# A change to a kernel

A Trainium2 kernel in raw Bass. Each change is traced through the code before it is run; then its result is given, and at the end why.

## The inputs

From the reference program:

~~~python
D_MODEL = 1024
BATCH = 1
SEQ = 256
DEPTH = 2
MIX_WIDTH = D_MODEL
GM_HEADS = 4
GM_WIDTH = MIX_WIDTH // 2
GM_HEAD_DIM = GM_WIDTH // GM_HEADS
GM_CHUNK = 128
GLA_HEADS = 4
GLA_WIDTH = MIX_WIDTH - GM_WIDTH
GLA_DV = GLA_WIDTH // GLA_HEADS
GLA_KEY_WIDTH = GLA_WIDTH // 2
GLA_DK = GLA_KEY_WIDTH // GLA_HEADS
GLA_GATE_RANK = 16
GLA_TAU = 16.0
GLA_CHUNK = 64
IN_COLS = 2 * GM_WIDTH + 2 * GLA_KEY_WIDTH + 2 * GLA_WIDTH + GLA_GATE_RANK
D_FF = 2816
N_EXPERTS = 8
TOP_K = 2
D_FF_EXPERT = 3584
N_DENSE = (DEPTH + 1) // 2
N_MOE = DEPTH // 2
LN_EPS = 1e-5
RMS_EPS = 1e-6
DEEPNORM_ALPHA = (2 * DEPTH) ** 0.25
DEEPNORM_BETA = (8 * DEPTH) ** -0.25
GRID_W = 64
HEAD_DIM = 64
A_HEADS = 8
A_KV_HEADS = 2
B_HEADS = 8
B_KV_HEADS = 2
C_HEADS = D_MODEL // HEAD_DIM
Q_BLOCK = 128
WINDOW = 128
NA_KH = 8
NA_KW = 16
MEM_TOKENS = 256
MEM_HEADS = 4
MEM_HEAD_DIM = D_MODEL // MEM_HEADS
D_FF_2 = 256 * ((8 * D_MODEL // 3 + 255) // 256)
ROPE_THETA = 10000.0
N_ODD = DEPTH // 2
def setup_inputs(seed=0):
    out = dict(first_inputs(seed))
    for name, value in second_inputs(seed + 1).items():
        if name != "x":
            out[name + "_2"] = value
    return out
def setup_inputs(seed=0):
    import zlib
    import numpy as np
    out = dict(_drawn_inputs(seed))
    spreads = {}
    factors = {'gm_ln_b': 8.0,
     'gla_ba': 4.957,
     'ab_q_gain_2': 8.0,
     'ab_k_gain_2': 8.0,
     'ab_sink_2': 8.0,
     'c_rpb_2': 8.0}
    for name, (base, spread) in spreads.items():
        noise = np.random.default_rng([zlib.crc32(name.encode()), seed]).standard_normal(out[name].shape)
        drawn = base * np.exp(spread * noise) if base else spread * noise
        out[name] = __import__('jax').numpy.asarray(drawn.astype(out[name].dtype))
    for name, factor in factors.items():
        out[name] = (out[name] * factor).astype(out[name].dtype)
    return out
~~~

## The kernel

This version passes the check below. Parts that the changes do not touch are left out, as marked.

~~~python
import numpy as np
import concourse.bass as bass
from concourse import mybir
P = 128
F32 = mybir.dt.float32
F32R = mybir.dt.float32r
ALU = mybir.AluOpType
ACT = mybir.ActivationFunctionType
AX = mybir.AxisListType
T = 256
TT = T // P
D = 1024
# ... lines 13 to 24 left out
HD = 64
# ... lines 26 to 38 left out
AHEAD = 4
CONST = {}
def build_constants():
    cols = []
    def add(name, a):
        a = np.asarray(a, np.float32).reshape(P, -1)
        start = sum(c.shape[1] for c in cols)
        CONST[name] = (start, a.shape[1])
        cols.append(a)
    eye = np.eye(P, dtype=np.float32)
    add("identity", eye)
# ... lines 50 to 64 left out
    add("slot_number", np.tile(np.arange(P), (P, 1)))
    e = np.arange(N_EXP)
    add("earlier_expert", np.tile((e[None, :] < e[:, None]).astype(np.float32).reshape(1, -1), (P, 1)))
    return np.concatenate(cols, axis=1)
CONST_ARRAY = build_constants()
class Steps:
    def __init__(self, nc, name, counted, by=1):
        self.sem = nc.alloc_semaphore(name)
        self.known = counted.get(name, {})
        self.made = {}
        self.value = 0
        self.by = by
    def step(self, *keys):
        self.value += self.by
        for key in keys:
            assert key not in self.made, key
            self.made[key] = self.value
        return self.sem, self.by
    def same(self, key, made):
        self.made[key] = self.made[made]
    def at(self, *key):
        if self.known:
            return self.sem, self.known[key]
        return self.sem, 1
class Queue:
    def __init__(self, eng):
        self.eng = eng
        self.passed = {}
    def wait_ge(self, sem, value):
        if self.passed.get(sem, 0) < value:
            self.passed[sem] = value
            self.eng.wait_ge(sem, value)
class Program:
    def __init__(self, nc, a, out, counted):
        self.nc, self.a, self.out = nc, a, out
        self.pe, self.act, self.dve = Queue(nc.tensor), Queue(nc.scalar), Queue(nc.vector)
        self.pool, self.sp = Queue(nc.gpsimd), Queue(nc.sync)
        self.all_steps = {}
        self.counted = counted
        self.t = self.steps("tensor_results")
        self.rounded = self.steps("weights_rounded")
        self.s = self.steps("scalar_results")
        self.split = self.steps("weights_split")
# ... lines 108 to 114 stand in the diff
        self.norm_g_landed = self.steps("norm_gain_landed", 16)
        self.gain_landed = self.steps("gains_landed", 16)
        self.stored = self.steps("stores", 16)
        self.place_memory()
        self.plan_slots()
    def steps(self, name, by=1):
        self.all_steps[name] = made = Steps(self.nc, name, self.counted, by)
        return made
    def place_memory(self):
        nc = self.nc
        base = (nc.sbuf_base + 31) // 32 * 32
        at = [base]
        def put(name, shape, dt=F32):
            words = int(np.prod(shape[1:]))
            offset = at[0]
            at[0] += (words * 4 + 31) // 32 * 32
            return nc.alloc_sbuf_tensor_at(name, shape, dt, offset=offset)
        def over(name, shape, dt, offset):
            return nc.alloc_sbuf_tensor_at(name, shape, dt, offset=offset)
        x_at = at[0]
        self.x_hi = put("x_hi", [P, KT, T], F32R)
        self.x_lo = put("x_lo", [P, KT, T], F32R)
        self.rows = put("x_rows", [P, TT, D])
        gain_at = at[0]
        self.gain = put("gain_bias", [P, 2, D])
        self.consts = put("consts", [P, CONST_ARRAY.shape[1]])
        self.params = put("param_rows", [P, P])
        self.cols = put("param_cols", [P, P])
        self.pickT = put("pickT", [P, TT, P], F32R)
        self.stats = put("stats", [P, TT, 2, 6])
        self.mv = put("mean_var", [P, TT, 2])
        self.rstd = put("rstd", [P, TT])
        self.minus_half = put("minus_half", [P, 32])
        small_at = at[0]
        self.small = put("small", [P, 512])
        self.place = put("slot_of_token", [P, TT, N_EXP])
        self.chosen = put("chosen", [P, TT, N_EXP])
        self.slot_gate = put("slot_gate", [P, 1])
        self.overflow = put("overflow", [P, 1], mybir.dt.int32)
        self.biggest = put("largest_count", [P, 1])
        self.sink = put("sink", [P, 8])
        self.gains = put("gains", [P, 2, HD])
        self.gates = put("gates", [P, TT, N_EXP])
# ... lines 158 to 239 left out
    def const(self, name):
        start, n = CONST[name]
        return self.consts[:, start:start + n]
    def plan_slots(self):
# ... lines 244 to 255 left out
        self.ring = Ring(self, self.landed, self.rounded, self.split)
        self.first_loads = {}
        for st, stage in enumerate(self.stages):
# ... lines 259 to 284 left out
        self.ring.place([st for st, stage in enumerate(self.stages) if stage[0] in ("gla", "ab", "c", "mem")])
    def plan_attention(self, st, blocks, wo, last_head):
        n = 2 * len(blocks)
        self.ring.square_blocks(st, [(w, c, kh) for w, c in blocks + [(wo, 0), (wo, 512)] for kh in range(2)])
# ... lines 289 to 295 left out
class Ring:
    def __init__(self, p, landed, rounded, split):
        self.p, self.landed, self.rounded, self.split = p, landed, rounded, split
        self.names, self.load, self.frees = [], {}, []
        self.slot, self.before = {}, {}
# ... lines 301 to 303 left out
    def square_blocks(self, st, blocks):
        for n, (w, col, kh) in enumerate(blocks):
            src = w[kh * 512:(kh + 1) * 512, col:col + 512].rearrange("(k p) n -> p k n", p=P)
            self.add((st, n), [("whole", src)])
# ... lines 308 to 312 left out
    def down(self, st, q, w_down, row):
        self.add((st, "down", q), [("rows", w_down[row:row + FC, 0:D].rearrange("(j p) n -> p j n", p=P))])
# ... lines 315 to 323 left out
        for k, (q, tt) in enumerate(order):
# ... lines 325 to 344 left out
    def place(self, mixers, slots=range(RING)):
# ... lines 346 to 348 left out
        for name in self.names:
            while True:
# ... lines 351 to 356 left out
                if holder is None:
                    free.append((self.slot[what], ("used", what)))
                else:
                    free.append((what, holder))
            self.slot[name], self.before[name] = free.pop(0)
        for what, holder in coming:
            assert holder is not None or what in self.slot
    def fetch(self, *names):
        p = self.p
        for name in names:
            i = self.slot[name]
            raw = p.raw[i]
            if self.before[name] is not None:
                p.sp.wait_ge(*p.t.at(*self.before[name]))
            views = {
                "whole": raw[:, :].rearrange("p (k n) -> p k n", k=4),
                "gate": raw[:, :].rearrange("p (k m n) -> p k m n", k=4, m=2)[:, :, 0, :],
                "up": raw[:, :].rearrange("p (k m n) -> p k m n", k=4, m=2)[:, :, 1, :],
                "rows": raw[:, :].rearrange("p (j n) -> p j n", j=2),
            }
            for view, src in self.load[name]:
                p.nc.sync.dma_start(views[view], src).then_inc(*self.landed[i].step((name, view)))
    def round(self, *names):
        p = self.p
        for name in names:
            i = self.slot[name]
            p.act.wait_ge(*self.landed[i].at(name, self.load[name][-1][0]))
            p.nc.scalar.activation(p.part_hi[i][:, :], p.raw[i][:, :], ACT.Copy).then_inc(*self.rounded.step((name,)))
    def subtract(self, *names):
        p = self.p
        for name in names:
            i = self.slot[name]
# ... lines 389 to 391 left out
    def ready(self, name):
        self.p.pe.wait_ge(*self.split.at(name))
        i = self.slot[name]
# ... lines 395 to 399 left out
def pe_turn_block(p, src, bank, *key):
    nc = p.nc
    for k in range(4):
        mm = nc.tensor.transpose(p.bank[bank][:, k * P:(k + 1) * P], src[:, k * P:(k + 1) * P], p.const("identity"))
    mm.then_inc(*p.t.step(key))
def pe_turn_rows(p, st, tt):
    p.pe.wait_ge(*p.v.at("rows", st, tt))
    for half in range(2):
        pe_turn_block(p, p.rows[:, tt, half * 512:(half + 1) * 512], 2 * tt + half, "rows_turned", st, 2 * tt + half)
# ... lines 409 to 415 left out
def pe_rows_block(p, st, n, tt, bank, hi, lo, name, x=False, between=None):
    pe = p.pe
    for kh in range(2):
        slot = (st, n + kh)
        w_hi, w_lo = p.ring.ready(slot)
        if x:
            pe.wait_ge(*p.v.at("x", st, 2 * tt + kh))
        mm = pe_four(p, p.bank[bank][:, :], hi, lo, kh, tt, w_hi, w_lo, kh == 0, kh == 1)
        if kh == 0:
            if tt == 1:
                mm.then_inc(*p.t.step(("used", slot)))
            if between is not None:
                between()
    if tt == 1:
        mm.then_inc(*p.t.step((name, st, n, tt), ("used", slot)))
    else:
        mm.then_inc(*p.t.step((name, st, n, tt)))
def pe_transposed(p, st, n, banks, hi, lo, name):
    for kh in range(2):
        slot = (st, n + kh)
        w_hi, w_lo = p.ring.ready(slot)
        for b in range(2):
            for m in (2 * b, 2 * b + 1):
                for k in range(4):
                    kk = kh * 4 + k
                    w = slice(k * 512 + m * P, k * 512 + (m + 1) * P)
                    mm = product(p.nc, p.bank[banks[b]][:, (m % 2) * T:(m % 2 + 1) * T], w_hi[:, w], w_lo[:, w],
                                 hi[:, kk, :], lo[:, kk, :], start=(kk == 0 and m % 2 == 0), stop=(kk == KT - 1))
        if kh == 0:
            mm.then_inc(*p.t.step(("used", slot)))
        else:
            mm.then_inc(*p.t.step((name, st, n), ("used", slot)))
def pe_out_part(p, st, n, tt, half, kh, hi, lo):
    slot = (st, n)
    w_hi, w_lo = p.ring.ready(slot)
    mm = pe_four(p, p.bank[2 * tt + half][:, :], hi, lo, kh, tt, w_hi, w_lo, kh == 0, kh == 1)
    made = []
    if tt == 1:
        made.append(("used", slot))
    if kh == 1:
        made.append(("acc", st, tt, half))
    if made:
        mm.then_inc(*p.t.step(*made))
def pe_out_projection(p, st, n, hi, lo):
    following = p.stages[st + 1][0]
    for tt in range(TT):
        for half in range(2):
            for kh in range(2):
                if tt == 1 and half == 1 and kh == 1 and following != "mem":
                    pe_turn_rows(p, st, 0)
                pe_out_part(p, st, n + 2 * half + kh, tt, half, kh, hi, lo)
        if tt == 0 and following == "mem":
# ... lines 468 to 479 stand in the diff
    mm.then_inc(*p.t.step(("columns",)))
    p.pe.wait_ge(*p.v.at("columns"))
def pe_ffn_up(p, st, k, q, tt, kh):
    slot = (st, "up", q, kh)
    w_hi, w_lo = p.ring.ready(slot)
    p.pe.wait_ge(*p.v.at("x", st, 2 * tt + kh))
    mm = pe_four(p, p.bank[4 + k % 2][:, :], p.x_hi, p.x_lo, kh, tt, w_hi, w_lo, kh == 0, kh == 1)
    made = []
    if kh == 1:
        made.append(("up", st, k))
    if tt == 1:
        made.append(("used", slot))
    if made:
        mm.then_inc(*p.t.step(*made))
def pe_ffn_turn(p, st, k):
    pe = p.pe
    pe.wait_ge(*p.v.at("h", st, k))
    if k >= 2:
        pe.wait_ge(*p.v.at("hT", st, k - 2))
    for j in range(2):
        mm = p.nc.tensor.transpose(p.bank[6 + k % 2][:, j * P:(j + 1) * P], p.h[k % 2][:, j * P:(j + 1) * P], p.const("identity"))
    mm.then_inc(*p.t.step(("h_turned", st, k)))
def pe_ffn_down(p, st, k, q, tt):
    slot = (st, "down", q)
    w_hi, w_lo = p.ring.ready(slot)
    p.pe.wait_ge(*p.v.at("hT", st, k))
    for j in range(2):
        for half in range(2):
            cols = slice(j * D + half * 512, j * D + (half + 1) * 512)
            mm = product(p.nc, p.bank[2 * tt + half][:, :], p.hT_hi[k % 2][:, j, :], p.hT_lo[k % 2][:, j, :],
                         w_hi[:, cols], w_lo[:, cols], start=(q == 0 and j == 0), stop=(q == NFF - 1 and j == 1))
    made = [("down", st, k)]
    if q == NFF - 1:
        made += [("acc", st, tt, 0), ("acc", st, tt, 1)]
    if tt == 1:
        made.append(("used", slot))
    mm.then_inc(*p.t.step(*made))
def pe_ffn(p, st):
    order = ffn_order()
    for k, (q, tt) in enumerate(order):
        if k >= 2:
            p.pe.wait_ge(*p.v.at("h", st, k - 2))
        pe_ffn_up(p, st, k, q, tt, 0)
        if k:
            pe_ffn_turn(p, st, k - 1)
        if k == 1 and st:
            pe_turn_rows(p, st - 1, 1)
        pe_ffn_up(p, st, k, q, tt, 1)
        if k:
            pe_ffn_down(p, st, k - 1, *order[k - 1])
    k = len(order) - 1
    pe_ffn_turn(p, st, k)
    if st + 1 < len(p.stages):
        pe_turn_rows(p, st, 0)
    pe_ffn_down(p, st, k, *order[k])
def pe_gla(p, st, layer):
    pe, nc, g = p.pe, p.nc, p.gla
# ... lines 537 to 542 stand in the diff
    pe_rows_block(p, st, 2, 1, 7, p.x_hi, p.x_lo, "vg")
    pe.wait_ge(*p.v.at("a_parts", st))
    for k in range(KT):
        mm = product(nc, p.bank[2][0:GLA_RANK, 0:T], g["a_hi"][:, k, :], g["a_lo"][:, k, :],
                     p.x_hi[:, k, :], p.x_lo[:, k, :], start=(k == 0), stop=(k == KT - 1))
    mm.then_inc(*p.t.step(("a_low_rank", st)))
    if st == 0:
        pe_columns(p)
    pe.wait_ge(*p.v.at("a_low_rank", st))
    pe.wait_ge(*p.small_landed[st].at("gm_b"))
    for dt in range(2):
        mm = nc.tensor.matmul(p.bank[3][:, dt * T:(dt + 1) * T], g["wa2"][:, dt * P:(dt + 1) * P], p.small[0:GLA_RANK, 0:T],
                              start=True, stop=True, skip_group_check=True)
    mm.then_inc(*p.t.step(("z", st)))
    pe_transposed(p, st, 4, [0, 1], p.x_hi, p.x_lo, "qk")
    for tt in range(TT):
        pe.wait_ge(*p.s.at(("u", "vg")[tt], st, 0))
        pe_rows_block(p, st, 6, tt, 4 + tt, p.x_hi, p.x_lo, "v")
    pe.wait_ge(*p.v.at("k_for_chunk", st))
    for jt in range(TT):
        for dt in range(2):
            out = p.bank[2 * jt + dt][:, :].rearrange("p (h i) -> p h i", h=2)
            for c in range(2 * jt, NCH):
                i = slice(c * GLA_CHUNK, (c + 1) * GLA_CHUNK)
                mm = nc.tensor.matmul(out[:, :, i], g["k_for_chunk"][:, c, dt, jt * P:(jt + 1) * P], g["q_heads"][:, dt, :, i],
                                      start=True, stop=True, skip_group_check=True)
    mm.then_inc(*p.t.step(("scores", st)))
    pe.wait_ge(*p.g.at("ws_masked", st))
    pe.wait_ge(*p.s.at("u", st, 1))
    for h in range(GM_HEADS):
        mm = nc.tensor.transpose(p.bank[6][:, h * P:(h + 1) * P], g["ws"][:, h, :], p.const("identity"))
    mm.then_inc(*p.t.step(("ws_turned", st)))
    def gating():
        pe.wait_ge(*p.s.at("wsT", st))
        pe.wait_ge(*p.g.at("v_normed", st, 1))
        for tt in range(TT):
            for h in range(GM_HEADS):
                mm = nc.tensor.matmul(p.bank[tt][:, h * P:(h + 1) * P], g["wsT"][:, h, :],
                                      g["vg"][:, tt, h * P:(h + 1) * P], start=True, stop=True, skip_group_check=True)
        mm.then_inc(*p.t.step(("gating", st)))
    def turn_cat(half, banks):
        for tt in range(TT):
            pe.wait_ge(*p.v.at("cat", st, half, tt))
            src = g["silu_g"] if half else g["u"]
            pe_turn_block(p, src[:, tt, :], banks[tt], "cat_turned", st, half, tt)
    pe.wait_ge(*p.s.at("vg", st, 1))
    pe_rows_block(p, st, 8, 0, 7, p.x_hi, p.x_lo, "g")
    pe.wait_ge(*p.s.at("v", st, 1))
    pe.wait_ge(*p.g.at("scores_masked", st, 1))
    for tt in range(TT):
# ... lines 593 to 599 left out
    pe_rows_block(p, st, 8, 1, 6, p.x_hi, p.x_lo, "g")
# ... lines 601 to 629 left out
def pe_turn_p(p, st, i, prob):
# ... lines 631 to 635 left out
    for qt in range(TT):
        for kt in range(TT):
            mm = nc.tensor.transpose(p.bank[b][:, kt * T + qt * P:kt * T + (qt + 1) * P],
                                     prob[i % 3][:, qt, kt * P:(kt + 1) * P], p.const("identity"))
    mm.then_inc(*p.t.step(("p_turned", st, i)))
def pe_weigh(p, st, i, hd, pT, after):
    pe, nc = p.pe, p.nc
    b, rows, parts = hd["out"]
# ... lines 644 to 646 left out
    for j in range(parts):
        for kt in range(TT):
            mm = nc.tensor.matmul(p.bank[b][rows, j * T:(j + 1) * T], hd["v"](kt, j), pT[i % 2][:, kt, :],
# ... lines 650 to 666 left out
def pe_turn_heads(p, st, kind, tile, b):
    pe, nc = p.pe, p.nc
    for tt in range(TT):
        pe.wait_ge(*p.v.at("rotated", st, kind, tt))
    for tt in range(TT):
        mm = nc.tensor.transpose(p.bank[b][:, tt * P:(tt + 1) * P],
                                 p.ab["rot"][:, tt, 2 * tile:2 * tile + 2, :].rearrange("p h d -> p (h d)"),
                                 p.const("identity"))
    mm.then_inc(*p.t.step(("heads_turned", st, kind, tile)))
def pe_ab(p, st):
# ... lines 677 to 679 left out
    pe_rows_block(p, st, 0, 0, 4, p.x_hi, p.x_lo, "proj", x=True)
    pe_rows_block(p, st, 2, 0, 5, p.x_hi, p.x_lo, "proj", between=second_rows)
    pe_rows_block(p, st, 0, 1, 6, p.x_hi, p.x_lo, "proj", x=True)
    pe_rows_block(p, st, 2, 1, 7, p.x_hi, p.x_lo, "proj")
    pe_rows_block(p, st, 4, 0, 0, p.x_hi, p.x_lo, "proj")
    pe_rows_block(p, st, 4, 1, 1, p.x_hi, p.x_lo, "proj")
# ... lines 686 to 701 left out
def pe_c(p, st):
# ... lines 703 to 705 left out
    pe_rows_block(p, st, 0, 0, 4, p.x_hi, p.x_lo, "v_att", x=True)
    pe_rows_block(p, st, 2, 0, 5, p.x_hi, p.x_lo, "v_att", between=second_rows)
    pe_rows_block(p, st, 0, 1, 6, p.x_hi, p.x_lo, "v_att", x=True)
    pe_rows_block(p, st, 2, 1, 7, p.x_hi, p.x_lo, "v_att")
    pe_transposed(p, st, 4, [0, 1], p.x_hi, p.x_lo, "qT")
    pe_transposed(p, st, 6, [2, 3], p.x_hi, p.x_lo, "qT")
    pe.wait_ge(*p.s.at("v_att", st, 1, 0))
    pe_transposed(p, st, 8, [4, 5], p.x_hi, p.x_lo, "kT")
    pe.wait_ge(*p.s.at("v_att", st, 1, 1))
    pe_transposed(p, st, 10, [6, 7], p.x_hi, p.x_lo, "kT")
    pe_attention(p, st, c_heads(p, st), [g["p0"], g["p1"], g["p2"]], [g["pT0"], g["pT1"]], {})
    pe_out_projection(p, st, 12, g["cat_hi"], g["cat_lo"])
def pe_mem(p, st):
# ... lines 719 to 723 left out
    for tt in range(TT):
        pe.wait_ge(*p.s.at("kT", st, 0, tt))
        pe_rows_block(p, st, 4, tt, 4 + tt, p.mem_hi, p.mem_lo, "v_att")
    pe_turn_rows(p, st - 1, 1)
    for tt in range(TT):
        pe.wait_ge(*p.s.at("kT", st, 1, tt))
        pe_rows_block(p, st, 6, tt, 6 + tt, p.mem_hi, p.mem_lo, "v_att")
    for n in range(4):
        pe.wait_ge(*p.v.at("x", st, n))
    for half in range(2):
        pe_transposed(p, st, 8 + 2 * half, [2 * half, 2 * half + 1], p.x_hi, p.x_lo, "qT")
    pe_attention(p, st, mem_heads(p, st), [g["p0"], g["p1"], g["p2"]], [g["pT0"], g["pT1"]], {})
    pe_out_projection(p, st, 12, g["cat_hi"], g["cat_lo"])
def pe_router(p, st):
# ... lines 738 to 742 left out
    for k in range(KT):
        mm = product(nc, p.bank[4][0:E, 0:T], p.router_hi[:, k, :], p.router_lo[:, k, :],
                     p.x_hi[:, k, :], p.x_lo[:, k, :], start=(k == 0), stop=(k == KT - 1))
    mm.then_inc(*p.t.step(("router",)))
    pe.wait_ge(*p.v.at("logitT"))
    for tt in range(TT):
        mm = nc.tensor.transpose(p.bank[5][:, tt * P:(tt + 1) * P], p.logitT[:, tt * P:(tt + 1) * P], p.const("identity"))
# ... lines 750 to 767 left out
        for tt in range(TT):
# ... lines 769 to 775 left out
    for tt in range(TT):
# ... lines 777 to 779 left out
def pe_expert_up(p, st, q):
# ... lines 781 to 785 left out
    for kh in range(2):
        slot = (st, "up", q, kh)
        w_hi, w_lo = p.ring.ready(slot)
# ... lines 789 to 793 left out
        if kh == 0:
            mm.then_inc(*p.t.step(("used", slot)))
    mm.then_inc(*p.t.step(("up", q), ("used", slot)))
def pe_expert_turn(p, q):
# ... lines 798 to 806 left out
    for j in range(2):
        mm = nc.tensor.transpose(p.bank[bank][:, j * P:(j + 1) * P], p.h[q % 2][:, j * P:(j + 1) * P], p.const("identity"))
    mm.then_inc(*p.t.step(("h_turned", q)))
def pe_expert_down(p, st, q):
    pe, nc = p.pe, p.nc
    slot, par = (st, "down", q), q % 2
    e, first = q // 14, q % 14 == 0
    w_hi, w_lo = p.ring.ready(slot)
# ... lines 815 to 822 left out
    mm.then_inc(*p.t.step(("down", q), ("used", slot)))
def pe_turn_pick(p, e):
# ... lines 825 to 827 left out
    for tt in range(TT):
        mm = nc.tensor.transpose(p.bank[7][:, tt * P:(tt + 1) * P], p.pick[:, tt, 0:P].bitcast(F32), p.const("identity"))
# ... lines 830 to 833 left out
    for tt in range(TT):
# ... lines 835 to 861 left out
def act_x(p, st, tt):
    for half in range(2):
        n = 2 * tt + half
        p.act.wait_ge(*p.t.at("rows_turned", st - 1, n))
        act_high_and(p, p.x_hi[:, half * 4:half * 4 + 4, tt * P:(tt + 1) * P],
                     p.bank[n][:, :].rearrange("p (k t) -> p k t", k=4), "x_hi", st, n)
def act_ahead(p, st, i, j):
    p.ring.round(*p.first_loads[st][i:j])
# ... lines 870 to 882 left out
def act_ffn(p, st):
# ... lines 884 to 886 left out
    for k, (q, tt) in enumerate(order):
# ... lines 888 to 891 left out
        early, late = dense_splits(p, st, k)
        p.ring.round(*early)
# ... lines 894 to 902 left out
def act_gla(p, st, layer):
# ... lines 904 to 913 left out
        for tt in range(TT):
# ... lines 915 to 942 left out
    for tt in range(TT):
# ... lines 944 to 960 left out
    for tt in range(TT):
# ... lines 962 to 968 left out
    act_ahead(p, st + 1, 0, 2)
    act_x(p, st + 1, 0)
    act_ahead(p, st + 1, 2, 4)
# ... lines 972 to 1004 left out
def act_out_projection(p, st):
    act_ahead(p, st + 1, 0, 2)
    if p.stages[st + 1][0] == "mem":
# ... lines 1008 to 1012 left out
        act_ahead(p, st + 1, 2, 4)
    else:
        act_ahead(p, st + 1, 2, 3)
        act_x(p, st + 1, 0)
        act_ahead(p, st + 1, 3, 4)
# ... lines 1018 to 1091 left out
    for tt in range(TT):
# ... lines 1093 to 1095 left out
    for tt in range(TT):
# ... lines 1097 to 1105 left out
def act_router(p, st):
# ... lines 1107 to 1113 left out
    for n in range(4):
        cols = slice(n % 2 * 512, (n % 2 + 1) * 512)
        act_high_and(p, p.n_hi[:, n // 2, cols], p.rows[:, n // 2, cols], "n_hi", n)
    alpha = p.stages[st][5]
    for n in range(4):
        x = p.rows[:, n // 2, n % 2 * 512:(n % 2 + 1) * 512]
# ... lines 1120 to 1129 left out
def act_experts(p, st, last=True):
# ... lines 1131 to 1147 left out
    for e in range(N_EXP):
# ... lines 1149 to 1155 left out
        if last and e + 1 == N_EXP:
            act_ahead(p, st + 1, 0, 1)
# ... lines 1158 to 1166 left out
def dve_x(p, st, tt):
    for half in range(2):
        n = 2 * tt + half
        at = slice(half * 4, half * 4 + 4), slice(tt * P, (tt + 1) * P)
        p.dve.wait_ge(*p.s.at("x_hi", st, n))
        dve_low(p, p.x_lo[:, at[0], at[1]], p.bank[n][:, :].rearrange("p (k t) -> p k t", k=4), p.x_hi[:, at[0], at[1]], "x", st, n)
def dve_ahead(p, st, i, j):
    p.ring.subtract(*p.first_loads[st][i:j])
def dve_sum(p, st, tt):
    dve, nc = p.dve, p.nc
    eps, alpha = p.stages[st][4:6]
    for half in range(2):
        x = p.rows[:, tt, half * 512:(half + 1) * 512]
# ... lines 1180 to 1183 left out
    for half in range(2):
# ... lines 1185 to 1188 left out
        made = nc.vector.bn_stats(p.stats[:, tt, half, :], p.rows[:, tt, half * 512:(half + 1) * 512])
# ... lines 1190 to 1195 left out
def dve_norm(p, st, tt):
    dve, nc = p.dve, p.nc
    x = p.rows[:, tt, :]
# ... lines 1199 to 1203 left out
    nc.vector.scalar_tensor_tensor(out=x, in0=x, scalar=p.rstd[:, tt:tt + 1], in1=p.gain[:, 1, :],
                                   op0=ALU.mult, op1=ALU.add).then_inc(*p.v.step(("rows", st, tt)))
# ... lines 1206 to 1208 left out
def dve_ffn(p, st):
# ... lines 1210 to 1213 left out
    for k, (q, tt) in enumerate(order):
# ... lines 1215 to 1218 left out
            *p.v.step(("h", st, k)))
        early, late = dense_splits(p, st, k)
        p.ring.subtract(*early)
        if k == last - 1:
            dve_sum(p, st, 0)
        dve.wait_ge(*p.s.at("hT_hi", st, k))
        dve_low(p, p.hT_lo[k % 2][:, :, :], p.bank[6 + k % 2][:, 0:FC].rearrange("p (j t) -> p j t", j=2),
                p.hT_hi[k % 2][:, :, :], "hT", st, k)
        if k == 0 and st:
            dve_x(p, st, 1)
        if k == last - 1:
            dve_norm(p, st, 0)
        if k == last and not final:
            dve_x(p, st + 1, 0)
        p.ring.subtract(*late)
    dve_rows(p, st, 1)
def dve_gla(p, st, layer):
    dve, nc, g = p.dve, p.nc, p.gla
    slots = p.first_loads[st]
    vst = p.vstats
    rs = p.inv[:, 0:8].rearrange("p (t h) -> p t h", t=TT)
    log_a, tmp, b_cum, exp_b = g["log_a"], g["tmp_a"], g["b_cum"], g["exp_b"]
    if st:
        dve_x(p, st, 1)
    dve.wait_ge(*p.s.at("a_hi", st))
    dve_low(p, g["a_lo"][:, :, :], g["a_raw"][:, :, :], g["a_hi"][:, :, :], "a_parts", st)
    p.ring.subtract(slots[4], slots[5])
    dve.wait_ge(*p.t.at("a_low_rank", st))
    nc.vector.tensor_copy(p.small[0:GLA_RANK, 0:T], p.bank[2][0:GLA_RANK, 0:T]).then_inc(*p.v.step(("a_low_rank", st)))
    if st == 0:
        dve.wait_ge(*p.t.at("columns"))
        nc.vector.tensor_copy(p.cols[:, :], p.bank[3][:, 0:P]).then_inc(*p.v.step(("columns",)))
        dve.wait_ge(*p.v.at("columns"))
    dve.wait_ge(*p.t.at("z", st))
    for dt in range(2):
        c = 8 + 2 * layer + dt
        made = nc.vector.tensor_scalar(log_a[:, dt, :], p.bank[3][:, dt * T:(dt + 1) * T], p.cols[:, c:c + 1], None, ALU.add)
    made.then_inc(*p.v.step(("z", st)))
    dve.wait_ge(*p.s.at("abs_z", st))
    nc.vector.tensor_scalar(log_a[:, :, :], log_a[:, :, :], 0.0, None, ALU.min).then_inc(*p.v.step(("z_min", st)))
    dve.wait_ge(*p.s.at("ln_z", st))
    dve.wait_ge(*p.v.at("z_min", st))
# ... lines 1261 to 1266 stand in the diff
    span = p.spans
    dve.wait_ge(*p.v.at("b_cum", st))
    nc.vector.tensor_copy(span[:, :, 0:1], tot[:, :, 0:1])
    nc.vector.tensor_copy(span[:, :, 2:3], tot[:, :, 1:2])
    nc.vector.tensor_copy(span[:, :, 5:6], tot[:, :, 2:3]).then_inc(*p.v.step(("spans_1", st)))
    dve.wait_ge(*p.v.at("spans_1", st))
    nc.vector.tensor_tensor(span[:, :, 1:2], span[:, :, 0:1], tot[:, :, 1:2], ALU.add)
    nc.vector.tensor_tensor(span[:, :, 4:5], span[:, :, 2:3], tot[:, :, 2:3], ALU.add).then_inc(*p.v.step(("spans_2", st)))
    dve.wait_ge(*p.v.at("spans_2", st))
    nc.vector.tensor_tensor(span[:, :, 3:4], span[:, :, 1:2], tot[:, :, 2:3], ALU.add).then_inc(*p.v.step(("spans", st)))
    p.ring.subtract(slots[6])
    dve.wait_ge(*p.s.at("vg", st, 1))
    for tt in range(TT):
        for h in range(GM_HEADS):
            made = nc.vector.bn_stats(vst[:, tt, h, 0:6], g["vg"][:, tt, h * P:(h + 1) * P])
    made.then_inc(*p.v.step(("v_stats", st)))
    dve.wait_ge(*p.v.at("v_stats", st))
    for tt in range(TT):
        for h in range(GM_HEADS):
            made = nc.vector.bn_aggr(vst[:, tt, h, 6:8], vst[:, tt, h, 0:6])
    made.then_inc(*p.v.step(("v_mean_var", st)))
    dve.wait_ge(*p.v.at("v_mean_var", st))
    nc.vector.tensor_scalar(rs, vst[:, :, :, 7], LN_EPS, None, ALU.add).then_inc(*p.v.step(("v_eps_added", st)))
    dve.wait_ge(*p.s.at("exp_b", st))
    dve.wait_ge(*p.t.at("qk", st, 4))
    dve.wait_ge(*p.g.at("q_zero", st))
    for dt in range(2):
        for hh in range(2):
            part = slice(hh * HD, (hh + 1) * HD)
            nc.vector.scalar_tensor_tensor(
                out=g["q_heads"][part, dt, hh, :], in0=p.bank[0][part, dt * T:(dt + 1) * T],
                scalar=GLA_DK ** -0.5, in1=exp_b[part, dt, :], op0=ALU.mult, op1=ALU.mult)
    dve.wait_ge(*p.s.at("exp_minus_b", st))
    nc.vector.tensor_tensor(g["k_inv"][:, :, :], p.bank[1][:, :].rearrange("p (d t) -> p d t", d=2), tmp[:, :, :],
                            ALU.mult).then_inc(*p.v.step(("k_inv", st)))
    p.ring.subtract(slots[7])
    kc = g["k_for_chunk"]
    dve.wait_ge(*p.v.at("k_inv", st))
    dve.wait_ge(*p.g.at("k_zero", st))
    dve.wait_ge(*p.s.at("exp_spans", st))
    for c in range(NCH):
        cs = slice(c * GLA_CHUNK, (c + 1) * GLA_CHUNK)
# ... lines 1309 to 1318 left out
    for tt in range(TT):
# ... lines 1320 to 1326 left out
    for tt in range(TT):
# ... lines 1328 to 1333 left out
        for tt in range(TT):
# ... lines 1335 to 1346 left out
        for tt in range(TT):
# ... lines 1348 to 1362 left out
def dve_out_projection(p, st):
    dve_ahead(p, st + 1, 0, 2)
    if p.stages[st + 1][0] == "mem":
# ... lines 1366 to 1372 left out
        dve_ahead(p, st + 1, 2, 4)
    else:
        dve_rows(p, st, 0)
        dve_ahead(p, st + 1, 2, 3)
        dve_x(p, st + 1, 0)
        dve_ahead(p, st + 1, 3, 4)
    dve_rows(p, st, 1)
def dve_attention(p, st, heads, scale, prob, cat_hi, cat_lo, meanwhile):
    dve, nc = p.dve, p.nc
    n = len(heads)
    for i in range(n + 4):
        if i < n:
# ... lines 1385 to 1392 left out
            else:
# ... lines 1394 to 1397 left out
                for qt in range(TT):
                    bias = hd["bias"](qt)
                    rows = lambda ap: ap.rearrange("p (m w) -> p m w", w=bias.shape[2])
                    made = nc.vector.scalar_tensor_tensor(
                        out=rows(P_[:, qt, :]), in0=rows(p.bank[b][:, qt * T:(qt + 1) * T]), scalar=scale,
# ... lines 1403 to 1516 left out
def dve_router(p, st):
# ... lines 1518 to 1538 left out
    for tt in range(TT):
# ... lines 1540 to 1567 left out
    for tt in range(TT):
# ... lines 1569 to 1575 left out
    for n in range(4):
        tt, half = divmod(n, 2)
        cols = slice(half * 512, (half + 1) * 512)
        dve.wait_ge(*p.s.at("n_hi", n))
        dve_low(p, p.n_lo[:, tt, cols], p.rows[:, tt, cols], p.n_hi[:, tt, cols], "n_lo", n)
# ... lines 1581 to 1598 left out
    for tt in range(TT):
# ... lines 1600 to 1611 left out
def dve_experts(p, st, last=True):
    dve, nc = p.dve, p.nc
    def chunk(q, after=None):
# ... lines 1615 to 1631 left out
    def add(e):
        for tt in range(TT):
            for half in range(2):
                part = p.rows[:, tt, half * 512:(half + 1) * 512]
# ... lines 1636 to 1643 left out
    for e in range(N_EXP):
# ... lines 1645 to 1648 left out
        if last and e + 1 == N_EXP:
            dve_ahead(p, st + 1, 0, 1)
# ... lines 1651 to 1657 left out
def pool_load(p, landed, name, dst, src):
    p.nc.gpsimd.dma_start(dst, src).then_inc(*landed.step((name,)))
# ... lines 1660 to 1670 left out
def pool_gain(p, st):
    pool, (gain, bias) = p.pool, p.stages[st][2:4]
    if st:
        pool.wait_ge(*p.v.at("rows", st - 1, 1))
# ... lines 1675 to 1703 left out
    for tt in range(TT):
        nc.gpsimd.tensor_tensor(g["vg"][:, tt, :], g["vg"][:, tt, :], g["gm_g"][:, :], ALU.mult).then_inc(
            *p.g.step(("v_gained", st, tt)))
        pool.wait_ge(*p.g.at("v_gained", st, tt))
        nc.gpsimd.tensor_tensor(g["vg"][:, tt, :], g["vg"][:, tt, :], g["gm_b"][:, :], ALU.add).then_inc(
            *p.g.step(("v_normed", st, tt)))
    for jt in range(TT):
        sT = g["scoresT"][:, jt, :, jt * P:(jt + 1) * P]
        pool.wait_ge(*p.s.at("scores", st, jt, 1))
        nc.gpsimd.affine_select(out=sT, in_=sT, compare_op=ALU.is_ge, fill=0.0, base=0,
                                pattern=[[0, GLA_HEADS], [1, P]], channel_multiplier=-1).then_inc(
            *p.g.step(("scores_masked", st, jt)))
    pool.wait_ge(*p.t.at("ws_turned", st))
    pool_load(p, p.norm_g_landed, st, g["norm_g"][:, :], a["gla_norm_g"][layer].partition_broadcast(P))
    pool.wait_ge(*p.norm_g_landed.at(st))
    for tt in range(TT):
        if tt:
            pool.wait_ge(*p.v.at("o_mean_square", st))
            pool_power(p, p.inv[:, 0:8], p.minus_half[:, 0:8], "o_rstd", st)
        pool.wait_ge(*p.s.at("silu_g", st, tt))
        nc.gpsimd.tensor_tensor(g["silu_g"][:, tt, :], g["silu_g"][:, tt, :], g["norm_g"][:, :], ALU.mult).then_inc(
            *p.g.step(("gate_gained", st, tt)))
def pool_router(p, st):
    pool, nc = p.pool, p.nc
    pool.wait_ge(*p.t.at("cat_turned", st - 1, 1, 1))
    pool_load(p, p.small_landed[st], "router", p.router_raw[:, :, :], p.a["router_w"][0].rearrange("(k p) e -> p k e", p=P))
    nc.gpsimd.memset(p.logitT[:, :], 0.0).then_inc(*p.g.step(("logitT_zero",)))
    nc.gpsimd.memset(p.before_me[:, :, :], 1.0).then_inc(*p.g.step(("before_me_ones",)))
    pool.wait_ge(*p.g.at("before_me_ones"))
    strict = p.before_me[:, 0, :]
    nc.gpsimd.affine_select(out=strict, in_=strict, compare_op=ALU.is_gt, fill=0.0, base=0, pattern=[[1, P]],
                            channel_multiplier=-1).then_inc(*p.g.step(("before_me",)))
def pool_ab(p, st):
    pool, nc = p.pool, p.nc
    def rotate(kind, tt):
        cos, sin, x1, x2, (s0, s1, s2) = ab_rotation(p, kind, tt)
        if kind:
            pool.wait_ge(*p.s.at("proj", st, 2, tt))
            pool.wait_ge(*p.v.at("rotated", st, 0, tt))
        else:
            pool.wait_ge(*p.v.at("rms_gained", st, tt))
        nc.gpsimd.tensor_tensor(s2, x2, cos, ALU.mult).then_inc(*p.g.step(("x2_cos", st, kind, tt)))
# ... lines 1746 to 1751 stand in the diff
        rotate(0, tt)
    for tt in range(TT):
        rotate(1, tt)
def pool_c(p, st):
    pool, nc, bias = p.pool, p.nc, p.qkv["bias"]
    rpb = p.a["c_rpb_2"]
    n_dr, n_dc = 2 * NA_KH - 1, 2 * NA_KW - 1
    for ro in range(2):
        for h in range(C_HEADS):
            off = h * n_dr * n_dc + (NA_KH - 1 - 2 - ro) * n_dc + NA_KW - GRID_W
            src = bass.AP(rpb.tensor, off, [[1, GRID_W], [n_dc, BIAS_ROWS], [1, GRID_W]])
            pool_load(p, p.small_landed[st], ("bias", ro, h), bias[ro * GRID_W:(ro + 1) * GRID_W, h, :, :], src)
    pool.wait_ge(*p.small_landed[st].at(("bias", 1, C_HEADS - 1)))
    for h in range(C_HEADS):
        nc.gpsimd.tensor_tensor(bias[:, h, :, :], bias[:, h, :, :],
                                p.const("neighbours").unsqueeze(1).to_broadcast([P, BIAS_ROWS, GRID_W]), ALU.add).then_inc(
            *p.g.step(("bias", st, h)))
def pool_mem(p, st):
    last = MIX_LAST[p.stages[st - 1][0]]
    p.pool.wait_ge(*p.t.at("weighed", st - 1, last))
    pool_load(p, p.small_landed[st], "mem", p.mem_row[:, :, :], p.a["mem_2"][0].rearrange("(t p) d -> p t d", p=P))
MIX_LAST = {"ab": 15, "c": 15, "mem": 3}
def ab_heads(p, st):
    g = p.ab
    window = p.const("window").rearrange("p (q k) -> p q k", q=TT)
    heads = []
    for kind in range(2):
        for h in range(8):
            rows = slice((h % 2) * HD, (h % 2 + 1) * HD)
            kv, tile = h // 4, kind * 4 + h // 2
            at = kind * 768 + 640 + kv * HD
            heads.append(dict(
                terms=[(g["qT"][rows, tile, :], g["kT"][rows, kind * 2 + kv, :])],
                v=lambda kt, j, at=at: g["proj"][:, kt, at:at + HD],
                bias=(lambda qt: window[:, qt, :].unsqueeze(1)) if kind else None, bias_ready=None,
                sink=p.sink[:, h:h + 1] if kind else None,
                out=(tile % 2, rows, 1), flush=(tile, 1) if h % 2 else None,
                ready=[("heads_turned", st, kind, 3 if kind else 5)]))
    return heads
def c_heads(p, st):
    g = p.qkv
    heads = []
    for h in range(C_HEADS):
        rows = slice((h % 2) * HD, (h % 2 + 1) * HD)
        heads.append(dict(
            terms=[(g["qT"][rows, h // 2, :], g["kT"][rows, h // 2, :])],
            v=lambda kt, j, h=h: g["v_att"][:, kt, h * HD:(h + 1) * HD],
            bias=lambda qt, h=h: g["bias"][:, h, 2 - 2 * qt:2 - 2 * qt + ROWS, ::-1],
            bias_ready=("bias", st, h), sink=None, out=((h // 2) % 2, rows, 1),
# ... lines 1801 to 1812 left out
    for st in stages:
# ... lines 1814 to 1825 left out
    for st in stages:
# ... lines 1827 to 1838 left out
    for st in stages:
# ... lines 1840 to 1851 left out
    for st in stages:
# ... lines 1853 to 1870 left out
def sync_store(p, st):
    sp, nc = p.sp, p.nc
    for tt in range(TT):
        sp.wait_ge(*p.v.at("rows", st, tt))
        for half in range(2):
            cols = slice(half * 512, (half + 1) * 512)
            nc.sync.dma_start(p.out[0, tt * P:(tt + 1) * P, cols], p.rows[:, tt, cols]).then_inc(*p.stored.step((tt, half)))
    sp.wait_ge(*p.stored.at(1, 1))
def experts_again(p, st):
# ... lines 1880 to 1886 left out
    kept = p.t, p.s, p.v, p.ring
    t, s, v = (p.steps(f"{n}_results_again") for n in ("tensor", "scalar", "vector"))
    again = Ring(p, [p.steps(f"slot{i}_landed_again", 16) for i in range(RING)], p.steps("weights_rounded_again"),
                 p.steps("weights_split_again"))
    again.expert_chunks(st)
    again.place([])
    back = Ring(p, [p.steps(f"slot{i}_landed_back", 16) for i in range(RING)], p.steps("weights_rounded_back"),
                p.steps("weights_split_back"))
    for name in names[:RING]:
        back.load[name], back.slot[name], back.before[name] = p.ring.load[name], p.ring.slot[name], None
    with nc.If(more > 0):
        for q in queues:
            q.wait_ge(*p.v.at("placed"))
            q.wait_ge(*p.s.at("total", 3))
            q.wait_ge(*p.ring.split.at(names[AHEAD - 1]))
            for name in names[:RING]:
                q.wait_ge(*p.landed[p.ring.slot[name]].at(name, p.ring.load[name][-1][0]))
        p.t, p.s, p.v, p.ring = t, s, v, again
        nc.vector.tensor_scalar(p.place[:, :, :], p.place[:, :, :], float(P), None, ALU.subtract).then_inc(*p.v.step(("moved",)))
        p.dve.wait_ge(*p.v.at("moved"))
        again.fetch(*again.names)
        again.round(*names[:AHEAD])
        again.subtract(*names[:AHEAD])
        pe_experts(p, st)
        act_experts(p, st, last=False)
        dve_experts(p, st, last=False)
        for q in queues:
            q.wait_ge(*p.v.at("added", N_EXP - 1, 1, 1))
        nc.vector.tensor_scalar(p.place[:, :, :], p.place[:, :, :], float(P), None, ALU.add).then_inc(*p.v.step(("moved_back",)))
        back.fetch(*names[:RING])
        back.round(*names[:AHEAD])
        back.subtract(*names[:AHEAD])
        for q in queues:
            q.wait_ge(*p.v.at("moved_back"))
            q.wait_ge(*back.split.at(names[AHEAD - 1]))
            for name in names[:RING]:
                q.wait_ge(*back.landed[back.slot[name]].at(name, back.load[name][-1][0]))
    p.t, p.s, p.v, p.ring = kept
    for q, was in zip(queues, passed):
        q.passed = was
def build_program(nc, args, out, counted):
    p = Program(nc, args, out, counted)
# ... lines 1929 to 1951 stand in the diff
    experts_again(p, moe)
    p.ring.fetch(*p.ring.names[early:])
    sync_store(p, len(p.stages) - 1)
    pe_experts(p, moe)
    pe_turn_rows(p, moe, 0)
    tensor_program(p, behind)
    act_experts(p, moe)
    act_ahead(p, moe + 1, 1, 2)
    act_x(p, moe + 1, 0)
    act_ahead(p, moe + 1, 2, AHEAD)
    scalar_program(p, behind)
    dve_experts(p, moe)
    dve_rows(p, moe, 0)
    dve_ahead(p, moe + 1, 1, 2)
    dve_x(p, moe + 1, 0)
    dve_ahead(p, moe + 1, 2, 3)
    dve_rows(p, moe, 1)
    dve_ahead(p, moe + 1, 3, AHEAD)
    vector_program(p, behind)
    pool_gain(p, moe)
    pool_rstd(p, moe, 0)
    pool_rstd(p, moe, 1)
    pool_gain(p, moe + 1)
    gpsimd_program(p, behind)
    return {name: made.made for name, made in p.all_steps.items()}
_INS = ["x", "w_in", "gm_ws", "gm_bs", "gm_ln_g", "gm_ln_b", "gla_wa2", "gla_ba", "gla_norm_g", "w_out", "ln_mix_g",
        "ln_mix_b", "ffn_w_gate", "ffn_w_up", "ffn_w_down", "router_w", "exp_w_gate", "exp_w_up", "exp_w_down",
        "ln_ffn_g", "ln_ffn_b", "mem_2", "ln_g_2", "ln_b_2", "ffn_w_gate_2", "ffn_w_up_2", "ffn_w_down_2",
        "ab_w_in_2", "ab_w_out_2", "ab_q_gain_2", "ab_k_gain_2", "ab_sink_2", "c_w_in_2", "c_w_out_2", "c_rpb_2",
        "mem_w_q_2", "mem_w_kv_2", "mem_w_o_2"]
def kernel(**inputs):
    import concourse.bacc as _bacc
    from concourse.bass_utils import run_bass_kernel_spmd as _run
    arrays = {}
    for name in _INS + ["consts"]:
        if name == "consts":
            a = CONST_ARRAY
        elif name == "c_rpb_2":
            a = np.ascontiguousarray(np.asarray(inputs[name])[..., ::-1])
        else:
            a = np.ascontiguousarray(inputs[name])
        arrays[f"in_{name}_dram"] = a
    counted = {}
    for _ in range(2):
        nc = _bacc.Bacc("TRN2", target_bir_lowering=False, num_devices=1)
        args = {}
        for name in _INS + ["consts"]:
            a = arrays[f"in_{name}_dram"]
            args[name] = nc.dram_tensor(f"in_{name}_dram", a.shape, mybir.dt.from_np(a.dtype), kind="ExternalInput").ap()
        out = nc.dram_tensor("out_dram", (1, T, D), F32, kind="ExternalOutput").ap()
        counted = build_program(nc, args, out, counted)
    r = _run(nc, [arrays], core_ids=[0])
    return r.results[0]["out_dram"]
~~~

## The check

Each version is built for the chip and then run in the instruction-level simulator with its race detector on. The run must end, and the outputs must be finite and agree with the reference within bounds. A version can fail by a data race, a semaphore race, a deadlock, NaN or inf, wrong values, a read of memory that it has not written, or a refusal by the build. The simulator fills memory that was never written with NaN and refuses most reads of bytes that still belong to an earlier tile. The race detector takes semaphore waits and drains, with what follows from them, as order. Queue order serves between TensorE's matmuls and transposes, except in the row-tile case below; on another engine it does not order a compute instruction's write after an earlier compute instruction's read, whatever the distance. It also counts as data races, when nothing orders them, two engines on one PSUM bank and 32-partition quadrant, reads included; two matmuls from different row tiles of one tiling mode into one bank and quadrant; and two Pool instructions in which different Q7 cores both read or both write the same 16 partitions, the cores being counted from each operand's start partition. A wait on an engine's compute instruction covers its earlier compute instructions. Most reads of SBUF or PSUM bytes last written under another tensor's name are refused, padding included.

## Change 1, to the kernel above

~~~diff
--- before.py
+++ after.py
@@ -108,7 +108,8 @@
         self.v = self.steps("vector_results")
         self.g = self.steps("gpsimd_results")
         self.landed = [self.steps(f"slot{i}_landed", 16) for i in range(RING)]
-        self.x_landed = self.steps("x_landed", 16)
+        self.x_landed = [self.steps(f"x_landed{tt}", 16) for tt in range(TT)]
+        self.identity_landed = self.steps("identity_landed", 16)
         self.const_landed = self.steps("consts_landed", 16)
         self.rows_landed = self.steps("param_rows_landed", 16)
         self.small_landed = {st: self.steps(f"small_landed{st}", 16) for st in (0, 2, 3, 6, 9, 10)}
@@ -468,12 +469,10 @@
             p.pe.wait_ge(*p.small_landed[st + 1].at("mem"))
             for b in range(4):
                 pe_turn_block(p, p.mem_row[:, b // 2, b % 2 * 512:(b % 2 + 1) * 512], 4 + b, "mem_turned", st + 1, b)
-def pe_start(p):
-    pe = p.pe
-    pe.wait_ge(*p.const_landed.at("consts"))
-    pe.wait_ge(*p.x_landed.at("x"))
-    for n in range(4):
-        pe_turn_block(p, p.rows[:, n // 2, n % 2 * 512:(n % 2 + 1) * 512], n, "rows_turned", -1, n)
+def pe_turn_x(p, tt):
+    p.pe.wait_ge(*p.x_landed[tt].at("x"))
+    for n in (2 * tt, 2 * tt + 1):
+        pe_turn_block(p, p.rows[:, tt, n % 2 * 512:(n % 2 + 1) * 512], n, "rows_turned", -1, n)
 def pe_columns(p):
     p.pe.wait_ge(*p.rows_landed.at("k_gain"))
     mm = p.nc.tensor.transpose(p.bank[3][:, 0:P], p.params[:, :], p.const("identity"))
@@ -537,6 +536,11 @@
     def second_rows():
         if st:
             pe_turn_rows(p, st - 1, 1)
+        else:
+            pe_turn_x(p, 1)
+    if st == 0:
+        pe.wait_ge(*p.identity_landed.at("identity"))
+        pe_turn_x(p, 0)
     pe_rows_block(p, st, 0, 0, 4, p.x_hi, p.x_lo, "u", x=True)
     pe_rows_block(p, st, 2, 0, 5, p.x_hi, p.x_lo, "vg", between=second_rows)
     pe_rows_block(p, st, 0, 1, 6, p.x_hi, p.x_lo, "u", x=True)
@@ -1261,6 +1265,7 @@
     nc.vector.tensor_tensor(log_a[:, :, :], log_a[:, :, :], tmp[:, :, :], ALU.subtract).then_inc(*p.v.step(("log_a", st)))
     flat = lambda t: t[:, :, :].rearrange("p d t -> p (d t)")
     dve.wait_ge(*p.v.at("log_a", st))
+    dve.wait_ge(*p.const_landed.at("consts"))
     nc.vector.tensor_tensor_scan(flat(b_cum), p.const("scan_keep"), flat(log_a), 0.0, ALU.mult, ALU.add).then_inc(
         *p.v.step(("b_cum", st)))
     tot = b_cum[:, :, :].rearrange("p d (c j) -> p d c j", j=GLA_CHUNK)[:, :, :, GLA_CHUNK - 1]
@@ -1746,6 +1751,7 @@
         pool.wait_ge(*p.v.at("x1_cos", st, kind, tt))
         pool.wait_ge(*p.g.at("x2_cos", st, kind, tt))
         nc.gpsimd.tensor_tensor(x1, x1, sin, ALU.mult).then_inc(*p.g.step(("x1_sin", st, kind, tt)))
+    pool.wait_ge(*p.const_landed.at("consts"))
     for tt in range(TT):
         pool.wait_ge(*p.v.at("mean_square", st, tt))
         pool_power(p, p.inv[:, tt * NH:(tt + 1) * NH], p.minus_half[:, 0:NH], "head_rstd", st, tt)
@@ -1929,23 +1935,32 @@
     moe = [st for st, stage in enumerate(p.stages) if stage[0] == "moe"][0]
     before, behind = range(0, moe), range(moe + 1, len(p.stages))
     early = p.ring.names.index(p.first_loads[moe][0]) + RING
-    nc.sync.dma_start(p.rows[:, :, :], args["x"][0].rearrange("(t p) d -> p t d", p=P)).then_inc(*p.x_landed.step(("x",)))
-    nc.sync.dma_start(p.consts[:, :], args["consts"]).then_inc(*p.const_landed.step(("consts",)))
-    p.ring.fetch(*p.ring.names[:early])
-    pe_start(p)
+    names = p.ring.names
+    eye = CONST["identity"][1]
+    x = lambda tt: nc.sync.dma_start(p.rows[:, tt, :], args["x"][0, tt * P:(tt + 1) * P, :]).then_inc(*p.x_landed[tt].step(("x",)))
+    x(0)
+    nc.sync.dma_start(p.consts[:, 0:eye], args["consts"][:, 0:eye]).then_inc(*p.identity_landed.step(("identity",)))
+    p.ring.fetch(*names[:2])
+    x(1)
+    p.ring.fetch(*names[2:4])
+    nc.sync.dma_start(p.consts[:, eye:], args["consts"][:, eye:]).then_inc(*p.const_landed.step(("consts",)))
+    p.ring.fetch(*names[4:early])
     tensor_program(p, before)
     pe_router(p, moe)
     act_x(p, 0, 0)
+    act_ahead(p, 0, 0, 2)
     act_x(p, 0, 1)
-    act_ahead(p, 0, 0, AHEAD)
+    act_ahead(p, 0, 2, AHEAD)
     scalar_program(p, before)
     act_router(p, moe)
     dve_x(p, 0, 0)
+    dve_ahead(p, 0, 0, 2)
     dve_x(p, 0, 1)
-    dve_ahead(p, 0, 0, AHEAD)
+    dve_ahead(p, 0, 2, AHEAD)
     vector_program(p, before)
     dve_router(p, moe)
     pool_start(p)
+    p.pool.wait_ge(*p.landed[p.ring.slot[names[1]]].at(names[1], "whole"))
     pool_gla_loads(p, 0, 0)
     pool_gain(p, 0)
     gpsimd_program(p, before)
~~~

### Trace

1. The hunks in order.
 - Semaphores: `x_landed` becomes two semaphores, and `identity_landed` is new, each stepping by 16.
 - `pe_start` is removed, with its waits on `const_landed` and `x_landed`. `pe_turn_x(p, tt)` replaces it: it reads `rows[:, tt, :]` and writes banks 2tt and 2tt+1.
 - `pe_gla`: in stage 0, `identity_landed` is awaited and `pe_turn_x(p, 0)` runs first. `pe_turn_x(p, 1)` runs inside `second_rows`.
 - `dve_gla`: a wait on `const_landed` before the scan.
 - `pool_ab`: the same wait before its loop.
 - `build_program`: x in two DMAs, consts in two DMAs, and fetches cut at 2 and 4. ACT and DVE now do two of the `AHEAD` weights before `x` half 1 and two after. Pool waits for `names[1]` to land.

2. New names. `p.x_landed[tt].step(("x",))` is made once for each tt and read by `p.x_landed[tt].at("x")`. Each of the two semaphores gets 16 and is awaited at 16. `identity_landed` is likewise stepped once and awaited at 16. `landed[i].step((name, view))` matches `at(names[1], "whole")`, since `square_blocks` loads with view "whole". The Trainium skill's DMA page says the full 16 means that all data landed. One DMA per semaphore keeps that exact. This closes.

3. DMA extents. x(0) writes `rows[:, 0, :]` from 128 rows of x, and x(1) writes `rows[:, 1, :]`. The identity is the first constant, 128 columns from column 0, so `[:, 0:eye]` is exactly `p.const("identity")`. The second consts DMA writes columns 128 onward, disjoint from what PE reads during the transposes. Shapes agree on both sides. No overlap arises.

4. Does a reader of other constants lose its order? `pe_start` formerly carried `const_landed` to everything behind it. The DVE scan reads `scan_keep` and now has its own wait directly before it. DVE work later on the queue comes after that wait. PE work from `k_for_chunk` onward waits on DVE results made after it. Pool has a wait in `pool_ab`. Whether `pool_start`, the left-out part of the Pool gla program or an early ACT line reads a constant is not printed, so nothing is found or excluded there.

5. Start of the PE queue, stage 0. `pe_turn_x(p, 0)` waits for x(0), then transposes into banks 0 and 1 and steps `("rows_turned", -1, 0)` and `(..., 1)`. Then `pe_rows_block(p, st, 0, 0, 4, ..., "u", x=True)` runs:
 - kh=0: `p.ring.ready((0, 0))`, wait for `x` 0, four products into bank 4.
 - kh=1: `ready((0, 1))`, wait for `x` 1, four products.
 ACT runs `act_x(p, 0, 0)`, which waits for `rows_turned` 0 and 1 and makes `x_hi` 0 and 1, then `act_ahead(p, 0, 0, 2)`, which rounds two weights. DVE runs `dve_x(p, 0, 0)` and `dve_ahead(p, 0, 0, 2)`. With two weights split and `x` 0 and 1 made, the "u" block for tt=0 completes, provided the two are slots (0, 0) and (0, 1).

6. Next on PE: `pe_rows_block(p, st, 2, 0, 5, ..., "vg", between=second_rows)`. The loop body with n=2, kh=0 is `slot = (st, n + kh)`, that is (0, 2), then `w_hi, w_lo = p.ring.ready(slot)`. `ready` begins with `self.p.pe.wait_ge(*self.split.at(name))`. Only after this wait and the four products does the code reach `if between is not None: between()`, which calls `pe_turn_x(p, 1)`. So the transposes of x half 1 stand behind the split of slot (0, 2) on the PE queue.

7. Question: who splits slot (0, 2), and does that producer wait for the transposes of half 1? ACT's queue in `build_program` is now:
 - `act_x(p, 0, 0)`
 - `act_ahead(p, 0, 0, 2)`
 - `act_x(p, 0, 1)`
 - `act_ahead(p, 0, 2, AHEAD)`
 `act_x(p, 0, 1)` has n = 2 and 3 and starts with `p.act.wait_ge(*p.t.at("rows_turned", st - 1, n))`, that is `("rows_turned", -1, 2)`. That step is made only by `pe_turn_x(p, 1)`. The rounding of the third and fourth weights stands behind this wait on the ACT queue. DVE is in the same position: `dve_x(p, 0, 1)` waits for `x_hi` 2 from ACT, and `dve_ahead(p, 0, 2, AHEAD)` comes after it.

8. The cycle: PE waits for split (0, 2). That split needs DVE to pass `dve_x(p, 0, 1)`, which needs `x_hi` 2 from ACT. ACT waits for `rows_turned` of n=2, and PE issues that only after passing split (0, 2). A wait blocks the instructions behind it on its own queue, so none of the three can move.

9. Could the hidden order of `first_loads[0]` open the cycle? The line that fills it is left out. Before `pe_turn_x(p, 1)`, PE needs three different names split: (0, 0), (0, 1) and (0, 2). Before ACT and DVE stop at half 1, only two names are rounded and subtracted. The semaphore `weights_split` therefore holds the steps of two names, and three distinct names cannot all have their values reached by then. No permutation helps. The names are three separate weight blocks, since `square_blocks` adds `(st, n)` one by one. The later `p.ring.subtract(slots[4], slots[5])` ahead of "qk", which starts at slot 4, also fits slot index equal to n.

10. Why did the earlier order work? `pe_start` ran all four transposes before any `ready`, so `act_x(p, 0, 1)` never depended on a weight. For later stages, `act_out_projection` runs `act_ahead` of (0, 2), (2, 3) and (3, 4) before the next stage's half 1. All four weights are then split before `second_rows` is needed. Stage 0 after the change has only two.

11. Can the first pass with empty `counted` hide this? There every `at` returns 1, but the second pass, which is the one run, uses the recorded values: `split` for (0, 2) is above what the first two names give. `Queue.passed` drops only waits already passed, and PE had passed only the split values of (0, 0) and (0, 1), so the third is issued.

12. Remaining places. Pool's new wait on `names[1]` needs only an SP fetch, whose first loads have no holder to wait for. SP issues x(1) and the rest of consts with no wait in front, so these land. The banks before the stop are 0 and 1 for turning and 4 for "u"; ACT and DVE read banks 0 and 1 after the PE steps. DVE's subtracting read of a bank waits for `x_hi` from ACT, so those two do not meet in one bank. No race shows in the printed part before the stop.

13. Weighing. The cycle PE → DVE → ACT → PE is met in the first stage on every schedule, whatever the DMA timing. The unprinted constant readers are only possible faults. The forecast is that the program stops with PE at the split of slot (0, 2) and ACT at `rows_turned` for n=2.

Verdict before the run: it deadlocks (chance of passing: 3 in 100).

### Result

The version deadlocked.

~~~text
DeadlockException: Deadlock detected!
simulate(): machine quiescent with 68 timeline(s) still parked — deadlock:
  core 0 I-183: parked on SemWait { wait: SyncWait { sync_type: semaphore, id: 100, ant_name: Some("tensor_results"), wait_mode: sem_ge_imm, wait_value: Some(7), wait_reg: None }, receive_overhead_ns: 0 }
  core 0 I-2366: parked on SemWait { wait: SyncWait { sync_type: semaphore, id: 100, ant_name: Some("tensor_results"), wait_mode: sem_ge_imm, wait_value: Some(4), wait_reg: None }, receive_overhead_ns: 8 }
  core 0 I-2746: parked on SemWait { wait: SyncWait { sync_type: semaphore, id: 102, ant_name: Some("scalar_results"), wait_mode: sem_ge_imm, wait_value: Some(3), wait_reg: None }, receive_overhead_ns: 7 }
[cut]
~~~

## Trying a fix

Step 8 found this cycle. In the cut message, ACT's line wants `tensor_results` 4, `rows_turned` n=2; DVE's wants `scalar_results` 3, `x_hi` n=2. PE stopped at 3. `pe_turn_x(p, 1)` must precede slot (0, 2); placing it after "u" keeps the two-and-two weight order.

~~~diff
--- before.py
+++ after.py
@@ -537,10 +537,10 @@
         if st:
             pe_turn_rows(p, st - 1, 1)
-        else:
-            pe_turn_x(p, 1)
     if st == 0:
         pe.wait_ge(*p.identity_landed.at("identity"))
         pe_turn_x(p, 0)
     pe_rows_block(p, st, 0, 0, 4, p.x_hi, p.x_lo, "u", x=True)
+    if st == 0:
+        pe_turn_x(p, 1)
     pe_rows_block(p, st, 2, 0, 5, p.x_hi, p.x_lo, "vg", between=second_rows)
     pe_rows_block(p, st, 0, 1, 6, p.x_hi, p.x_lo, "u", x=True)
~~~

The first "u" block needs only the two weights split before half 1. Then `pe_turn_x(p, 1)` waits for x alone, which frees ACT, DVE and the split of (0, 2). The counts stay: the overtaken "vg" products make no step, and banks 2 and 3 are still unused. The left-out order of `first_loads[0]` and an unseen reader of the late constants, which the deadlock may have hidden, remain the risks; a pass is likely. Chance of passing: 84 in 100.

The patched version passed the check.

The run confirms that the patched order passes, though not on a chip. The patch cures the fault; the first "vg" products now stand behind half 1's transposes, where the change had placed them in front. The printed lines of the message name no engine and PE's own line is not among them, so "PE stopped at 3" is read from the code, and the waits for 4 and 3 fit it. "`pe_turn_x(p, 1)` must precede slot (0, 2)" is too strong: preparing a third weight before half 1 on ACT and DVE would also serve, if that is (0, 2). The filling of `first_loads` is left out, but the pass settles that the first two weights serve "u": otherwise the patched "u" block would wait for a weight that stands behind half 1 on ACT and DVE.

## Why change 1 failed

Each engine's queue stops at its first unmet wait, so queues that wait on one another in a ring never move. Before the change, `pe_start` made all four transposes of x before any weight wait, which protected these lines. The same waits would hang a chip: the Trainium skill's page on debugging hangs names an unsatisfiable set of semaphore waits as a cause.

The trace in hindsight. The forecast before the first run was right, and for the right cause: step 6 set it up, with `ready` ahead of `between()`, and steps 7 and 8 closed the ring.

Step 10 is too narrow in its list. "`act_ahead` of (0, 2), (2, 3) and (3, 4)" holds only for the else branch; before a "mem" stage the second call is `act_ahead(p, st + 1, 2, 4)`. Its "For later stages" also leaves out stages that follow an FFN, whose `late` weights come from lines left out, and the stage after the experts, where `build_program` itself calls `act_ahead(p, moe + 1, 1, 2)` and `act_ahead(p, moe + 1, 2, AHEAD)`. Neither affects stage 0.

Step 9 met the left-out filling of `first_loads` by counting three names against two, which needs no order. Step 4's doubt about unprinted constant readers is settled, as far as the check goes, by the patched version, which passed with the same waits on constants.

To carry over. When weight preparation is interleaved with x halves on the producer queues, count how many weights are split before each producer's next wait on TensorE, direct or through another producer. Then check that TensorE reaches the awaited instruction without needing one weight more, noting that `between()` runs after that block's first `ready`.
